# A change to a kernel

A Trainium2 kernel in raw Bass. Each change is traced through the code before it is run; then its result is given, and at the end why.

## The inputs

From the reference program:

~~~python
D_MODEL = 1024
BATCH = 1
SEQ = 256
DEPTH = 2
ATTN_HEAD_DIM = 64
ATTN_HEADS = D_MODEL // (2 * ATTN_HEAD_DIM)
ATTN_WIDTH = ATTN_HEADS * 2 * ATTN_HEAD_DIM
Q_BLOCK = 128
NUM_BUCKETS = 32
MAX_EXACT = NUM_BUCKETS // 2
MAX_DISTANCE = 128
SSD_D_INNER = 2 * D_MODEL
SSD_HEAD_DIM = 64
SSD_HEADS = SSD_D_INNER // SSD_HEAD_DIM
SSD_GROUPS = 4
SSD_D_STATE = 128
SSD_CONV = 4
SSD_CHUNK = 128
SSD_CONV_DIM = SSD_D_INNER + 2 * SSD_GROUPS * SSD_D_STATE
SSD_IN_DIM = 2 * SSD_D_INNER + 2 * SSD_GROUPS * SSD_D_STATE + SSD_HEADS
FFN_DIM = D_MODEL * 7 // 2
N_EXPERTS = 8
TOP_K = 2
NORM_EPS = 1e-6
kernel_name = "hybrid_diffattn_ssd_moe"
_drawn_inputs = setup_inputs
def setup_inputs(seed: int = 0) -> dict:
    key = jax.random.key(seed)
    ks = iter(jax.random.split(key, 40))
    n_even = (DEPTH + 1) // 2
    n_odd = DEPTH // 2
    def nrm(shape, scale):
        return jax.random.normal(next(ks), shape, jnp.float32) * scale
    def gain(shape):
        return 1.0 + nrm(shape, 0.02)
    dt0 = jnp.exp(jax.random.uniform(next(ks), (n_odd, SSD_HEADS), jnp.float32)
                  * (math.log(0.1) - math.log(0.001)) + math.log(0.001))
    dt_bias = dt0 + jnp.log(-jnp.expm1(-dt0))
    a_log = jnp.log(jax.random.uniform(next(ks), (n_odd, SSD_HEADS), jnp.float32, minval=1.0, maxval=16.0))
    return {
        "x": nrm((BATCH, SEQ, D_MODEL), 1.0),
        "rel_bias": nrm((NUM_BUCKETS, ATTN_HEADS), 0.5),
        "norm_mix": gain((DEPTH, D_MODEL)),
        "norm_ffn": gain((DEPTH, D_MODEL)),
        "attn_w_in": nrm((n_even, D_MODEL, 3 * ATTN_WIDTH), D_MODEL ** -0.5),
        "attn_q_gain": gain((n_even, ATTN_HEAD_DIM)),
        "attn_k_gain": gain((n_even, ATTN_HEAD_DIM)),
        "attn_lambda": nrm((n_even, 4, ATTN_HEAD_DIM), 0.1),
        "attn_subln": gain((n_even, 2 * ATTN_HEAD_DIM)),
        "attn_w_out": nrm((n_even, ATTN_WIDTH, D_MODEL), ATTN_WIDTH ** -0.5),
        "ffn_w_gate": nrm((n_even, D_MODEL, FFN_DIM), D_MODEL ** -0.5),
        "ffn_w_up": nrm((n_even, D_MODEL, FFN_DIM), D_MODEL ** -0.5),
        "ffn_w_down": nrm((n_even, FFN_DIM, D_MODEL), FFN_DIM ** -0.5),
        "ssd_w_in": nrm((n_odd, D_MODEL, SSD_IN_DIM), D_MODEL ** -0.5),
        "ssd_conv_w": nrm((n_odd, SSD_CONV, SSD_CONV_DIM), SSD_CONV ** -0.5),
        "ssd_conv_b": nrm((n_odd, SSD_CONV_DIM), 0.02),
        "ssd_dt_bias": dt_bias,
        "ssd_a_log": a_log,
        "ssd_d": gain((n_odd, SSD_HEADS)),
        "ssd_norm": gain((n_odd, SSD_D_INNER)),
        "ssd_w_out": nrm((n_odd, SSD_D_INNER, D_MODEL), SSD_D_INNER ** -0.5),
        "moe_router": nrm((n_odd, D_MODEL, N_EXPERTS), D_MODEL ** -0.5),
        "moe_w_gate": nrm((n_odd, N_EXPERTS, D_MODEL, FFN_DIM), D_MODEL ** -0.5),
        "moe_w_up": nrm((n_odd, N_EXPERTS, D_MODEL, FFN_DIM), D_MODEL ** -0.5),
        "moe_w_down": nrm((n_odd, N_EXPERTS, FFN_DIM, D_MODEL), FFN_DIM ** -0.5),
    }
def setup_inputs(seed=0):
    import zlib
    import numpy as np
    out = dict(_drawn_inputs(seed))
    spreads = {}
    factors = {}
    for name, (base, spread) in spreads.items():
        noise = np.random.default_rng([zlib.crc32(name.encode()), seed]).standard_normal(out[name].shape)
        drawn = base * np.exp(spread * noise) if base else spread * noise
        out[name] = __import__('jax').numpy.asarray(drawn.astype(out[name].dtype))
    for name, factor in factors.items():
        out[name] = (out[name] * factor).astype(out[name].dtype)
    return out
~~~

## The kernel

This version passes the check below. Parts that the changes do not touch are left out, as marked.

~~~python
import math
from contextlib import ExitStack
import numpy as np
import concourse.bass as bass
from concourse import mybir
F32 = mybir.dt.float32
F32R = mybir.dt.float32r
I32 = mybir.dt.int32
ALU = mybir.AluOpType
ACT = mybir.ActivationFunctionType
AX_X = mybir.AxisListType.X
P = 128
D = 1024
KD = D // P
T = 256
TT = T // P
# ... lines 17 to 26 left out
SLOTS = 96
# ... lines 28 to 34 left out
RING = 7
# ... lines 36 to 38 left out
SLOT = 4096
# ... lines 40 to 46 left out
NCONST = _at
NORM_MIX, NORM_FFN, CONV_B, SSD_NORM, SUBLN, Q_GAIN, K_GAIN = 0, 16, 32, 56, 72, 73, 74
# ... lines 49 to 85 left out
class Chain:
    def __init__(self, eng, sem):
        self.eng, self.sem, self.n = eng, sem, 0
    def link(self, ins):
        self.n += 1
        ins.then_inc(self.sem, 1)
        self.eng.wait_ge(self.sem, self.n)
class Banks:
    def __init__(self, full, free, tile_end):
        self.full, self.free, self.tile_end = full, free, tile_end
        self.count, self.fulls = [0] * 8, [0] * 8
        self.at = {}
    def plan(self, name, bank, tile=None):
        self.at[name] = (bank, self.count[bank], self.fulls[bank], tile)
        self.count[bank] += 1
        self.fulls[bank] += tile is None
    def claim(self, pe, name):
        b, k = self.at[name][:2]
        if k:
            pe.wait_ge(self.free[b], k)
    def finish(self, ins, name):
        assert self.at[name][3] is None
        ins.then_inc(self.full[self.at[name][0]], 1)
    def ready(self, eng, name):
        b, _, k, tile = self.at[name]
        if tile:
            self.tile_end(eng, tile)
        else:
            eng.wait_ge(self.full[b], k + 1)
    def release(self, ins, name):
        ins.then_inc(self.free[self.at[name][0]], 1)
    def released(self, eng, name):
        b, k = self.at[name][:2]
        eng.wait_ge(self.free[b], k + 1)
# ... lines 120 to 149 left out
        tiles += [("gate", c), ("up", c)]
        if c:
            tiles.append(("down", c - 1))
    tiles.append(("down", NC_F - 1))
    return tiles
def hybrid_trunk(nc, x, rel_bias, norm_mix, norm_ffn, attn_w_in, attn_q_gain, attn_k_gain, attn_lambda,
# ... lines 156 to 160 left out
    ND = len(DT)
    ET = expert_tiles()
    EXPERT = {name: m for m, name in enumerate(ET)}
    NE = len(ET)
    assert NE % RING == 0
    with ExitStack() as ctx:
        def sb(name, shape, dt=F32):
            return ctx.enter_context(nc.sbuf_tensor(name, shape, dt))
        def sem(name):
            return ctx.enter_context(nc.semaphore(name))
        cst = sb("cst", [P, NCONST])
        colA = sb("colA", [P, 96])
        colB = sb("colB", [P, 80])
# ... lines 174 to 189 left out
        hTg = act_parts(2048, 2, KD, SLOTS)
        ehidT = act_parts(2048 + 1536, 2, 2, 4, SLOTS)
        HEAD = KD * T
        SLOT_AT = 4 * HEAD
        mem = sb("mem", [P, SLOT_AT + RING * SLOT])
# ... lines 195 to 200 left out
        def carve(spec, region, at, end):
            got = []
            for shape in spec:
                n = int(np.prod(shape))
                v = region[:, at:at + n]
                if len(shape) > 1:
                    names = " ".join("abc"[:len(shape)])
                    v = v.rearrange(f"p ({names}) -> p {names}", **{"abc"[i]: s for i, s in enumerate(shape)})
                got.append(v)
                at += n
            assert at <= end, (at, end)
            return got
        LAYER = (mem, 2 * HEAD, SLOT_AT + 3 * SLOT)
        qT, kT, V, oT, bias, A, L, lam_in, st, sqb, rq = carve(
            [(HEADS, T), (HEADS, T), (TT, D), (HEADS, T), (HEADS, T), (2, 384), (2, 2 * 384), (4 * HD,), (2, 16),
             (2, 512), (2, 512)], *LAYER)
        hid, sg = carve([(2, 4 * T), (4, 512)], *LAYER)
        hid = hid.rearrange("p b (f t) -> p b f t", f=4)
        (xsT, BT, CT, xd, xw, Bn, cbm, stS, dec, eC, cvb, wdt, dtv, dta, da, acs, w0, alog, rg) = carve(
            [(16, T), (4, T), (4, T), (2, 2 * 512), (2, 512), (2, P), (2, 2 * P), (2, 512), (4, 512), (2, 512),
             (2, 512), (KD, SH), (TT, SH), (TT, SH), (TT, SH), (TT, SH), (SH,), (2, SH), (2, T)], *LAYER)
        zr = slot_mem(3).rearrange("p (b t) -> p b t", b=16)
        xr = dec[:, 0:2, :]
        xin = slot_mem(3)[:, 0:TT * D].rearrange("p (a b) -> p a b", a=TT)
        hankel = slot_mem(3)[:, TT * D:SLOT].rearrange("p (h t) -> p h t", h=HEADS)
        AT = slot_mem(3)[:, 0:HEADS * 384].rearrange("p (h n) -> p h n", h=HEADS)
        onehot, ubias = tables[0:BUCKETS + 1, 0:NDIST], tables[0:HEADS, 384:384 + NDIST]
# ... lines 228 to 234 stand in the diff
        next_token, this_token = flag[0:SLOTS, 2:3], flag[0:SLOTS, 3:4]
        next_weight, this_weight = small[0:SLOTS, 41:42], small[0:SLOTS, 42:43]
        next_rate, this_rate = small[0:SLOTS, 43:44], small[0:SLOTS, 44:45]
        squared = small[:, 46:48]
# ... lines 239 to 245 left out
        def expert_landed(eng, tile, job):
            m = EXPERT[tile]
# ... lines 248 to 253 left out
        def C(name, n=P):
            a, b = CONSTS[name]
            return cst[0:n, a:b]
        bank = [ctx.enter_context(nc.psum_tensor(f"bank{b}", [P, 512], F32)) for b in range(8)]
        full = [sem(f"full{b}") for b in range(8)]
        free = [sem(f"free{b}") for b in range(8)]
        w_hi, w_lo = sem("w_hi"), sem("w_lo")
        w_used = sem("w_used")
        def dense_tile_end(eng, tile):
            eng.wait_ge(w_used, 4 * DENSE[tile] + 4)
        B = Banks(full, free, dense_tile_end)
# ... lines 265 to 271 left out
        for at in range(28):
# ... lines 273 to 287 left out
            if at % 4 == 0 and at < 24:
                t = at // 4
                for hf in range(2):
                    if t < 4:
                        B.plan(("qk", 2 * t + hf), 2 * (t % 2) + hf, ("attn_k" if t % 2 else "attn_q", t // 2))
                    else:
                        B.plan(("v", 2 * t - 8 + hf), 2 * (t % 2) + hf, ("attn_v", t - 4))
        for b in range(4):
            B.plan(("attn_acc", b), b, ("attn_out", 1) if b == 3 else None)
        B.plan(("ms", 1), 0)
        for c in range(NC_F):
            for hf in range(2):
                B.plan(("g", c, hf), 4 + hf, ("ffn_gate", c)), B.plan(("u", c, hf), 6 + hf, ("ffn_up", c))
        for b in range(4):
            B.plan(("ffn_acc", b), b, ("ffn_down", NC_F - 1) if b == 3 else None)
        B.plan(("ms", 2), 0), B.plan("dt", 1), B.plan("acs", 2)
        for i in range(12):
            B.plan(("conv", i), 4 + i % 4, CONV_TILES[i // 2])
        for g in range(GROUPS):
            B.plan(("xn", g, 0), 1), B.plan(("cb", g), 0), B.plan(("xn", g, 1), 2)
            B.plan(("z", g, 0), 0, ("ssd_z", g)), B.plan(("z", g, 1), 3, ("ssd_z", g))
            B.plan(("state", g), 1)
            for half in range(2):
                for c in range(TT):
                    B.plan(("ab", g, half, c), 4 + 2 * half + c)
            for half in range(2):
                B.plan(("y", g, half), 1 + half)
        for g in range(GROUPS):
            B.plan(("y_ms", g), 4 + g)
        for b in range(4):
            B.plan(("ssd_acc", b), b, ("ssd_out", 3) if b == 3 else None)
        XNAT_BANK = {0: 5, 2: 6, 1: 7, 3: 0}
# ... lines 320 to 326 stand in the diff
            J.plan(("g", c), c % 2), J.plan(("hidT", c), 6)
        J.plan(("gather", 0), 1), J.plan(("gather", 1), 3)
        J.plan("list", 7)
        USES = list(J.count)
        BASE = list(dense_uses)
        FULL_BASE = list(B.fulls)
        for b in (1, 3):
            BASE[b] += 1
            FULL_BASE[b] += 1
        WQ = 4 * ND
        EXPERT_BUFFER = [SPLITS] + [(WQ - SPLITS + i) % SPLITS for i in range(SPLITS)]
        def tile_finished(eng, tile, job):
            eng.wait_ge(w_used, job * 4 * NE + (WQ + 4 * EXPERT[tile] + 4))
        def job_ready(eng, name, job):
            b = J.at[name][0]
            alone = [n for n, (bb, *_) in J.at.items() if bb == b and n[0] != "g"]
            eng.wait_ge(full[b], job * len(alone) + (FULL_BASE[b] + alone.index(name) + 1))
        def job_claim(eng, name, job):
            b, k = J.at[name][:2]
            eng.wait_ge(free[b], job * USES[b] + (BASE[b] + k))
        def job_released(eng, name, job):
            b, k = J.at[name][:2]
            eng.wait_ge(free[b], job * USES[b] + (BASE[b] + k + 1))
        def gather_ready(eng, half, job):
            b = 1 + 2 * half
            assert USES[3] == 1 and FULL_BASE[b]
            eng.wait_ge(full[b], job + FULL_BASE[b])
# ... lines 354 to 362 left out
        in_ident, in_mix = sem("in_ident"), sem("in_mix")
        in_first = [sem(f"in_first{q}") for q in range(4)]
        qk_done = sem("qk_done")
        gate_silu_done, gate_scaled = sem("gate_silu_done"), sem("gate_scaled")
# ... lines 367 to 373 stand in the diff
        qk_sq, qk_rstd = sem("qk_sq"), sem("qk_rstd")
        lam_dot, lam_exp, lam_ready = sem("lam_dot"), sem("lam_exp"), sem("lam_ready")
        logit_ready, p_ready, attn_ready = sem("logit_ready"), sem("p_ready"), sem("attn_ready")
        o_sq, o_rstd, o_ready, o_hi, o_lo = sem("o_sq"), sem("o_rstd"), sem("o_ready"), sem("o_hi"), sem("o_lo")
# ... lines 378 to 385 left out
        place_ready = sem("place_ready")
# ... lines 387 to 389 left out
        hg_hi = sem("hg_hi")
# ... lines 391 to 399 left out
        SOURCE = {
            "attn_q": lambda t: cols(attn_w_in[0], 512 * t), "attn_k": lambda t: cols(attn_w_in[0], D + 512 * t),
# ... lines 402 to 424 left out
        def _(sp):
# ... lines 426 to 450 left out
            def job_tiles(e, job, first):
                for m, (kind, c) in enumerate(ET):
                    slot = EXPERT_SLOT[m % RING]
                    if not first or m >= RING:
                        sp.wait_ge(w_lo, job * 4 * NE + (WQ + 4 * (m - RING + 1)))
# ... lines 456 to 472 left out
        def _(pool):
# ... lines 474 to 498 left out
            def scale_z(g):
                for hf in range(2):
                    B.released(pool, ("z", g, hf))
# ... lines 502 to 505 left out
            pool.dma_start(gain_row[:, :], norm_ffn[1:2, :].broadcast_to([P, D])).then_inc(in_gain_row, 16)
            pool.wait_ge(w0_ready, 1)
            for g in range(GROUPS):
                B.released(pool, ("xn", g, 0))
# ... lines 510 to 517 left out
                for half in range(2):
                    B.released(pool, ("ab", g, half, 1))
                    nc.gpsimd.tensor_tensor(eC[:, half, :].rearrange("p (h l) -> p h l", l=P),
                                            eC[:, half, :].rearrange("p (h l) -> p h l", l=P),
                                            CT[:, g, P:T].unsqueeze(1).broadcast_to([P, 4, P]),
                                            ALU.mult).then_inc(ce_ready, 1)
            scale_z(GROUPS - 1)
# ... lines 525 to 536 stand in the diff
            pool.wait_ge(summed, 16)
            def add_rows(job):
                pool.wait_ge(y_ready_e, 2 * (job + 2))
                if job:
                    pool.wait_ge(summed, 16 * (job + 1))
                pool.indirect_dma_start(out[0], bass.IndirectOffsetOnAxis(this_token, 0), ynat[0:SLOTS, :], None,
                                        compute_op=ALU.add).then_inc(summed, 16)
            def fetch_rows(job):
# ... lines 545 to 547 left out
                pool.indirect_dma_start(hrow[0:SLOTS, :], None, h_rows, bass.IndirectOffsetOnAxis(next_token, 0))\
                    .then_inc(in_hrow, 16)
            def jobs(first, end):
                for job in range(first, end):
# ... lines 552 to 567 left out
        def _(pe):
            def mm(o, lhsT, rhs, start, stop, shared=False):
                return nc.tensor.matmul(o, lhsT, rhs, start=start, stop=stop, skip_group_check=shared)
# ... lines 571 to 601 left out
            def project(tile, banks, q, fresh=None):
# ... lines 603 to 611 left out
                last.then_inc(w_used, 1)
            def down(acc, tile, first, last_tile):
# ... lines 614 to 618 left out
                for q in range(4):
# ... lines 620 to 633 left out
                    last.then_inc(w_used, 1)
# ... lines 635 to 693 left out
            for t in range(6):
                tile = DT[t]
                for q in range(4):
# ... lines 697 to 702 left out
                    else:
# ... lines 704 to 712 left out
                        last.then_inc(w_used, 1)
# ... lines 714 to 756 left out
                        B.finish(nc.tensor.transpose(bank[0][:, T:T + P], BT[:, g, 0:P], C("ident")), ("cb", g))
# ... lines 758 to 771 left out
            for g in range(GROUPS):
# ... lines 773 to 791 left out
                B.released(pe, ("xn", g, 1))
                B.released(pe, ("state", g))
                for half in range(2):
                    B.claim(pe, ("y", g, half))
                    pe.wait_ge(m_ready, 4 * g + 2 * half + 2)
                    pe.wait_ge(ce_ready, 2 * g + half + 1)
                    for q in range(4):
                        o = bank[1 + half][HD * (q % 2):HD * (q % 2 + 1), (q // 2) * T:(q // 2 + 1) * T]
                        ch = (4 * half + q) * HD
                        mm(o[:, 0:P], xd[:, g % 2, ch:ch + HD], dec[:, 2 * half, q * P:(q + 1) * P], True, True)
                        mm(o[:, P:T], xd[:, g % 2, 512 + ch:512 + ch + HD], dec[:, 2 * half + 1, q * P:(q + 1) * P],
                           True, False)
                        last = mm(o[:, P:T], stS[:, g % 2, ch:ch + HD], eC[:, half, q * P:(q + 1) * P], False, True)
                    B.finish(last, ("y", g, half))
            for g in range(GROUPS):
                B.claim(pe, ("y_ms", g))
                pe.wait_ge(y_sq, g + 1)
                for b in range(4):
                    last = mm(bank[4 + g][:, 0:T], C("mean_g"), zr[:, 4 * g + b, :], b == 0, b == 3)
                B.finish(last, ("y_ms", g))
            for g in range(GROUPS):
                down("ssd_acc", ("ssd_out", g), g == 0, g == 3)
            pe.wait_ge(router_ready, 1)
            B.claim(pe, "logits")
            for b in range(4):
                B.released(pe, ("ssd_acc", b))
                for k in (2 * b, 2 * b + 1):
                    for tt in range(TT):
# ... lines 820 to 835 stand in the diff
            mm(bank[2][:, 0:2 * E], C("before"), sel[:, 0:2 * E], True, False)
# ... lines 837 to 855 stand in the diff
                    last = mm(bank[7][0:SLOTS, 0:JOBS + 2], Pm[:, tt, :], cj[:, tt, :], tt == 0, tt == 1)
                return last
            def first_list():
                pe.wait_ge(table_ready, 1)
                B.claim(pe, "list0")
                B.finish(slot_list(), "list0")
            def turn_rows(job):
                pe.wait_ge(in_hrow, job * 16 + 16)
                for half in range(2):
                    b = 1 + 2 * half
                    for q in range(4):
                        d = 4 * half + q
                        last = nc.tensor.transpose(bank[b][:, q * SLOTS:(q + 1) * SLOTS],
                                                   hrow[0:SLOTS, d * P:(d + 1) * P], cst[0:SLOTS, 0:SLOTS])
                    last.then_inc(full[b], 1)
            def job_body(job, first=False):
                def split_products(tile, act, o, first, last_one, between=None):
                    m = EXPERT[tile]
                    for q in range(4):
                        if between:
                            between(q)
                        pe.wait_ge(w_lo, job * 4 * NE + (WQ + 4 * m + q + 1))
                        buf = EXPERT_BUFFER[q % EXPERT_SPLITS]
                        for j in range(2):
                            w_h, w_l = (wsplit[:, buf, part, j * 512:(j + 1) * 512] for part in range(2))
                            mm(o(j), act(q, j, 0), w_h, first(q, j), False)
                            mm(o(j), act(q, j, 1), w_h, False, False)
                            last = mm(o(j), act(q, j, 0), w_l, False, last_one(q, j))
                        last.then_inc(w_used, 1)
                def projected(kind, c, b, between=None):
                    if kind == "gate":
                        job_claim(pe, ("g", c), job)
                    split_products((kind, c), lambda q, j, part: hTg[:, part, 2 * q + j, :],
                                   lambda j: bank[b][0:SLOTS, :],
                                   lambda q, j: q == 0 and j == 0, lambda q, j: q == 3 and j == 1, between)
                def down_chunk(c, between=None):
# ... lines 892 to 894 left out
                    split_products(("down", c), lambda q, j, part: ehidT[:, c % 2, part, q, :],
                                   lambda j: bank[4 + j][0:SLOTS, :],
                                   lambda q, j: c == 0 and q == 0, lambda q, j: c == NC_F - 1 and q == 3, between)
                def turn_hidden(c):
                    job_claim(pe, ("hidT", c), job)
                    pe.wait_ge(hid_ready, job * NC_F + (c + 1))
                    for j in range(4):
                        last = nc.tensor.transpose(bank[6][:, j * SLOTS:(j + 1) * SLOTS], ehid[0:SLOTS, j * P:(j + 1) * P],
                                                   cst[0:SLOTS, 0:SLOTS])
                    last.then_inc(full[6], 1)
# ... lines 905 to 920 stand in the diff
                        slot_list().then_inc(full[7], 1)
                    if 0 < c < NC_F - 1:
                        down_chunk(c - 1)
                def finish_hidden(q):
                    if q == 2:
                        turn_hidden(NC_F - 1)
                    if q == 3:
                        job_claim(pe, ("gather", 0), job)
                        job_claim(pe, ("gather", 1), job)
# ... lines 930 to 941 left out
        def _(act):
            chain = Chain(act, act_step)
            fn = nc.scalar.activation
            act.dma_start(cst[:, 0:P], const[:, 0:P]).then_inc(in_ident, 16)
            act.dma_start(rows[0:16, 1, :], norm_mix.rearrange("i (b p) -> (i b) p", p=P)).then_inc(in_mix, 16)
            act.dma_start(cst[:, P:NCONST], const[:, P:NCONST]).then_inc(in_const, 16)
# ... lines 948 to 957 left out
            def squares(n):
                for b in range(4):
                    B.released(act, (SUMMED[n], b))
                    fn(hT[:, 2 * b:2 * b + 2, :], xT[:, 2 * b:2 * b + 2, :], ACT.Square).then_inc(sq_ready, 1)
            def token_rms(n, width):
# ... lines 963 to 967 left out
                fn(rstd[:, 0:width], rstd[:, 0:width], ACT.Exp, scale=-0.5).then_inc(rstd_ready, 1)
            def split(n, q):
# ... lines 970 to 974 left out
                if i >= SPLITS:
                    act.wait_ge(w_used, i - SPLITS + 1)
# ... lines 977 to 983 left out
            def copy_v(t):
                for tt in range(TT):
                    B.ready(act, ("v", 2 * t + tt))
                    act.wait_ge(rstd_ready, 1)
                    B.release(fn(V[:, tt, t * 512:(t + 1) * 512], bank[2 * t + tt][:, :], ACT.Identity,
                                 scale=rstd[:, T + tt:T + tt + 1]), ("v", 2 * t + tt))
            def attention(at):
                if at in SQUARES_AT:
                    for hf in range(2):
# ... lines 993 to 996 left out
                        fn(sqb[:, hf, :].rearrange("p (a t) -> p a t", a=2), qk_at(i), ACT.Square).then_inc(qk_sq, 1)
# ... lines 998 to 1003 left out
                if at in QK_MEAN_AT:
                    for hf in range(2):
# ... lines 1006 to 1011 left out
                        fn(rq[:, hf, :], rq[:, hf, :], ACT.Exp, scale=-0.5).then_inc(qk_rstd, 1)
# ... lines 1013 to 1026 left out
                if at in VALUES_AT:
                    b = VALUES_AT[at]
                    B.ready(act, ("o", b))
                    fn(hT[:, 2 * b:2 * b + 2, :], bank[VALUES_BANK[b]][:, :], ACT.Square).then_inc(o_sq, 1)
                if at in O_MEAN_AT:
# ... lines 1032 to 1035 left out
                    fn(hT[:, 2 * b:2 * b + 2, :], hT[:, 2 * b:2 * b + 2, :], ACT.Exp, scale=-0.5).then_inc(o_rstd, 1)
# ... lines 1037 to 1041 left out
            def silu_gate(c):
                for hf in range(2):
                    B.released(act, ("g", c, hf))
                    fn(sg[:, 2 * (c % 2) + hf, :], sg[:, 2 * (c % 2) + hf, :], ACT.Silu).then_inc(gate_silu_done, 1)
# ... lines 1046 to 1061 left out
            def conv_silu(k):
# ... lines 1063 to 1065 left out
                fn(dest[:, at:at + 2, :], cvb[:, k % 2, :], ACT.Silu).then_inc(conv_out, 1)
            def ssd_decays():
                act.wait_ge(in_dt, 48)
                fn(alog[:, 0, :], alog[:, 0, :], ACT.Exp).then_inc(a_exp, 1)
                act.wait_ge(sp_abs, 1)
                chain.link(fn(dta[:, :, :], dta[:, :, :], ACT.Exp, scale=-1.0))
                fn(dta[:, :, :], dta[:, :, :], ACT.Ln, bias=C("one")).then_inc(sp_ln, 1)
            def core(g):
# ... lines 1074 to 1077 left out
                for half in range(2):
                    for c in range(TT):
# ... lines 1080 to 1083 left out
                        fn(dec[:, 2 * half + c, :], dec[:, 2 * half + c, :], ACT.Exp).then_inc(dec_ready, 1)
# ... lines 1085 to 1093 left out
            def gate_silu(groups):
                for g in groups:
                    act.wait_ge(z_scaled, 2 * g + 2)
                    fn(zr[:, 4 * g:4 * g + 4, :], zr[:, 4 * g:4 * g + 4, :], ACT.Silu).then_inc(z_silu, 1)
            def gated_squares(groups):
                for g in groups:
                    act.wait_ge(gated, g + 1)
                    fn(zr[:, 4 * g:4 * g + 4, :], xsT[:, 4 * g:4 * g + 4, :], ACT.Square).then_inc(y_sq, 1)
            def y_rms(g):
# ... lines 1103 to 1107 left out
                fn(rg[:, g % 2, :], rg[:, g % 2, :], ACT.Exp, scale=-0.5).then_inc(y_rstd, 1)
# ... lines 1109 to 1126 left out
            for n, (kind, t) in enumerate(DT):
# ... lines 1128 to 1146 left out
                if before in CONV_TILES:
                    i = CONV_TILES.index(before)
                    if i == 2:
                        act.wait_ge(w0_arg, 1)
                        fn(w0, w0, ACT.Exp).then_inc(w0_ready, 1)
# ... lines 1152 to 1194 left out
                if n == 0:
                    act.wait_ge(lam_dot, 2)
                    fn(small[:, 22:24], small[:, 20:22], ACT.Exp).then_inc(lam_exp, 1)
# ... lines 1198 to 1201 left out
                if before in CONV_TILES and before != ("ssd_b", 0):
                    conv_silu(2 * CONV_TILES.index(before))
# ... lines 1204 to 1210 left out
            def router_turns():
                for i, b in XNAT_BANK.items():
                    B.ready(act, ("xnat", i))
                    B.release(nc.scalar.copy(xnat[:, i // 2, (i % 2) * 512:(i % 2 + 1) * 512], bank[b][:, :]), ("xnat", i))
                for tt in range(TT):
                    B.released(act, ("xnat", 2 * tt))
# ... lines 1217 to 1231 stand in the diff
                act.wait_ge(top_diff, 1)
                fn(tw[:, 1, 0:TT], tw[:, 0, 0:TT], ACT.Exp).then_inc(top_exp, 1)
                nc.scalar.preload_act_table(ACT.Silu)
            def gathered(job):
                for half in range(2):
                    gather_ready(act, half, job)
                    nc.scalar.copy(hTg[:, 0, 4 * half:4 * half + 4, :], bank[1 + 2 * half][:, 0:4 * SLOTS])\
                        .then_inc(hg_hi, 1)
            def copy_result(job):
                act.wait_ge(w_used, job * 4 * NE + WQ)
                act.wait_ge(this_ready, job + 1)
                for half in range(2):
                    fn(ynat[0:SLOTS, half * 512:(half + 1) * 512], bank[4 + half][0:SLOTS, :], ACT.Identity,
                       scale=this_weight).then_inc(y_ready_e, 1)
            def job_body(job, first=False):
                def split(tile):
                    w = expert_landed(act, tile, job)
# ... lines 1249 to 1260 stand in the diff
                for tile in ET:
                    kind, c = tile
                    split(tile)
# ... lines 1264 to 1278 stand in the diff
                            copy_result(job)
            job_body(0, True)
            with act.Fori(1, E) as job:
                job_body(job)
# ... lines 1283 to 1289 left out
        def _(dve):
            chain = Chain(dve, dve_step)
            link = chain.link
            V_ = nc.vector
            tt_, ts_, stt = V_.tensor_tensor, V_.tensor_scalar, V_.scalar_tensor_tensor
            for i in range(4):
                B.ready(dve, ("x", i))
                B.release(V_.tensor_copy(xT[:, 2 * i:2 * i + 2, :], bank[4 + i][:, :]), ("x", i))
            def bias_and_skip_tables():
# ... lines 1299 to 1301 left out
                ts_(small[0:SH, 0:16], C("pair_of", SH), small[0:SH, 16:17], None, ALU.mult).then_inc(relb_set, 1)
# ... lines 1303 to 1336 left out
            def split(n, q):
# ... lines 1338 to 1346 left out
                tt_(lo, quarter(w, q), hi.bitcast(F32), ALU.subtract).then_inc(w_lo, 1)
            def input_lo(tile, src):
                place, i = row_input(tile)
                dve.wait_ge(in_hi, i + 1)
                tt_(place[:, 1], src, place[:, 0].bitcast(F32), ALU.subtract).then_inc(in_lo, 1)
# ... lines 1352 to 1355 left out
            def attention(at):
# ... lines 1357 to 1411 left out
                if at in O_SCALE_AT:
                    b = O_SCALE_AT[at]
                    pair = slice(2 * b, 2 * b + 2)
# ... lines 1415 to 1423 left out
                    tt_(place[:, 1], oT[:, pair, :], place[:, 0].bitcast(F32), ALU.subtract).then_inc(o_lo, 1)
# ... lines 1425 to 1481 left out
            def core_inputs(g):
                for c in range(TT):
# ... lines 1484 to 1490 left out
                    if c == 0:
# ... lines 1492 to 1494 left out
                        tt_(cbm[:, g % 2, :].rearrange("p (c l) -> p c l", l=P),
                            bank[0][:, 0:T].rearrange("p (c l) -> p c l", l=P),
                            C("upto").unsqueeze(1).broadcast_to([P, TT, P]), ALU.mult).then_inc(cbm_ready, 1)
# ... lines 1498 to 1530 left out
            def gate(groups):
# ... lines 1532 to 1632 left out
            def first_lo(q):
                w = expert_landed(dve, ET[0], 0)
                dve.wait_ge(w_hi, WQ + q + 1)
                hi, lo = (wsplit[:, EXPERT_BUFFER[q], part, :].rearrange("p (k n) -> p k n", n=w.shape[2])
                          for part in range(2))
                tt_(lo, quarter(w, q), hi.bitcast(F32), ALU.subtract).then_inc(w_lo, 1)
# ... lines 1639 to 1661 left out
            tt_(sel, oh1, oh2, ALU.add).then_inc(sel_ready, 1)
# ... lines 1663 to 1678 left out
            def pass_places():
                link(V_.tensor_reduce(tw[:, 0, E:E + 1], bank[2][:, 2 * E:3 * E], AX_X, ALU.max))
                B.release(ts_(flag[:, 0:1], tw[:, 0, E:E + 1], float(SLOTS), None, ALU.is_gt), "rank")
                B.released(dve, "rank")
# ... lines 1683 to 1686 left out
            def rated_difference():
                dve.wait_ge(token_rate, 1)
                tt_(tw[:, 0, 0:TT], tw[:, 0, 0:TT], rate, ALU.mult).then_inc(top_diff, 1)
            def later_places():
                for p in range(1, PASSES):
                    later = rj[:, :, p * E:(p + 1) * E]
                    link(ts_(under, place, float(p * SLOTS), float(T), ALU.is_lt, ALU.mult))
                    link(stt(out=later, in0=place, scalar=-float(p * SLOTS), in1=under, op0=ALU.add, op1=ALU.add))
                V_.memset(rj[:, :, JOBS:JOBS + 1], -1.0)
            def two_weights():
                dve.wait_ge(top_exp, 1)
                link(ts_(den, tw[:, 1, 0:TT], 1.0, None, ALU.add))
                link(V_.reciprocal(w1, den))
                link(tt_(w1, w1, rate, ALU.mult))
                link(tt_(w2, w1, tw[:, 1, 0:TT], ALU.mult))
            def combined_weights():
                tt_(comb, oh1, w1.unsqueeze(2).broadcast_to([P, TT, E]), ALU.mult)
                link(tt_(tmp, oh2, w2.unsqueeze(2).broadcast_to([P, TT, E]), ALU.mult))
                link(tt_(comb, comb, tmp, ALU.add))
                V_.tensor_copy(cj[:, :, 1:1 + E], comb)
                for p in range(1, PASSES):
                    link(ts_(under, place, float(p * SLOTS), None, ALU.is_ge))
# ... lines 1709 to 1725 stand in the diff
                V_.tensor_copy(next_token, bank[7][0:SLOTS, 0:1])
                B.release(V_.tensor_copy(next_weight, bank[7][0:SLOTS, 1:2]), "list0")
                B.released(dve, "list0")
                V_.tensor_copy(small[:, 31:32], small[:, 24:25]).then_inc(list_ready, 1)
            def take_rate(job):
                dve.wait_ge(list_ready, job + 1)
                V_.tensor_copy(this_rate, next_rate).then_inc(rate_ready, 1)
# ... lines 1733 to 1739 stand in the diff
                        ALU.subtract).then_inc(free[b], 1)
            def take_list(job):
                dve.wait_ge(summed, job * 16 + 16)
                dve.wait_ge(list_ready, job + 1)
                V_.tensor_copy(this_token, next_token)
                V_.tensor_copy(this_weight, next_weight).then_inc(this_ready, 1)
            def next_list(job):
                job_ready(dve, "list", job)
                dve.wait_ge(this_ready, job + 2)
                dve.wait_ge(rate_ready, job + 1)
                V_.tensor_copy(next_rate, bank[7][0:SLOTS, JOBS + 1:JOBS + 2])
                V_.tensor_copy(next_token, bank[7][0:SLOTS, 0:1])
# ... lines 1752 to 1757 stand in the diff
                    for q in range(4):
                        if tile == ET[0] and q == 1:
# ... lines 1760 to 1767 stand in the diff
                        dve.wait_ge(w_hi, job * 4 * NE + (WQ + n + 1))
                        hi, lo = (wsplit[:, EXPERT_BUFFER[n % EXPERT_SPLITS], part, :].rearrange("p (k n) -> p k n", n=w.shape[2])
                                  for part in range(2))
                        tt_(lo, quarter(w, q), hi.bitcast(F32), ALU.subtract).then_inc(w_lo, 1)
                def hidden(c):
                    job_released(dve, ("g", c), job)
                    tile_finished(dve, ("up", c), job)
                    if c:
                        job_ready(dve, ("hidT", c - 1), job)
                    tt_(ehid[0:SLOTS, :], esg[0:SLOTS, c % 2, :], bank[2 + c % 2][0:SLOTS, :], ALU.mult)\
                        .then_inc(hid_ready, 1)
                def hidden_lo(c):
                    dve.wait_ge(hid_hi, job * NC_F + (c + 1))
                    tt_(ehidT[:, c % 2, 1, :, :], bank[6][:, 0:4 * SLOTS].rearrange("p (k n) -> p k n", k=4),
                        ehidT[:, c % 2, 0, :, :].bitcast(F32), ALU.subtract).then_inc(free[6], 1)
                for tile in ET:
                    kind, c = tile
# ... lines 1785 to 1792 stand in the diff
                        hidden_lo(c - 1)
                    if tile == ("up", 1):
                        take_list(job)
                        places(job + 1)
                    if tile == ("up", 3):
                        next_list(job)
                    if tile == ("gate", 1):
                        hidden(0)
                    elif kind == "down" and c < NC_F - 1:
                        hidden(c + 1)
# ... lines 1803 to 1813 stand in the diff
            more = dve.value_load(flag[0:1, 0:1], min_val=0, max_val=1)
            with dve.If(more > 0):
                with dve.Fori(E, JOBS) as job:
                    job_body(job)
# ... lines 1818 to 1821 left out
def kernel(**inputs):
# ... lines 1823 to 1830 left out
    args.append(nc.dram_tensor("out", (1, T, D), F32, kind="ExternalOutput").ap())
# ... lines 1832 to 1834 left out
~~~

## The check

Each version is built for the chip and then run in the instruction-level simulator with its race detector on. The run must end, and the outputs must be finite and agree with the reference within bounds. A version can fail by a data race, a semaphore race, a deadlock, NaN or inf, wrong values, a read of memory that it has not written, or a refusal by the build. The simulator fills memory that was never written with NaN and refuses most reads of bytes that still belong to an earlier tile.

## Change 1, to the kernel above

~~~diff
--- before.py
+++ after.py
@@ -228,7 +228,7 @@
         scratch = nc.dram_tensor("bias_by_distance", (HEADS, 512), F32).ap()
         h_rows = nc.dram_tensor("h_rows", (T, D), F32).ap()
         xnat, hnat = carve([(TT, D), (TT, D)], mem, 2 * HEAD, SLOT_AT)
-        ehid, esg, Pm, ynat, gain_row = carve([(512,), (2, 512), (TT, SLOTS), (D,), (D,)], mem, 0, 2 * HEAD)
+        ehid, esg, ynat, Pm, gain_row = carve([(512,), (2, 512), (D,), (TT, SLOTS), (D,)], mem, 0, 2 * HEAD)
         hrow = hnat[:, 0, :]
         lg, oh, tw, rj, cj, router = carve(
             [(TT, E), (4, TT * E), (12, TT * E), (TT, JOBS + 1), (TT, JOBS + 2), (KD, E)], tables, 0, 768)
@@ -320,7 +320,7 @@
         B.plan("logits", 4)
         for i, b in XNAT_BANK.items():
             B.plan(("xnat", i), b)
-        B.plan("rank", 2), B.plan("list0", 7)
+        B.plan("rank", 2), B.plan(("gather", 2), 5), B.plan(("gather", 3), 6), B.plan("list0", 7)
         dense_uses = list(B.count)
         J = Banks(full, free, None)
         for c in range(NC_F):
@@ -367,7 +367,7 @@
         wdt_ready = sem("wdt_ready")
         taps_done = sem("taps_done")
         router_ready, in_gain_row, rows_ready = sem("router_ready"), sem("in_gain_row"), sem("rows_ready")
-        token_rate, rate_ready = sem("token_rate"), sem("rate_ready")
+        token_rate, rate_ready, squares_ready = sem("token_rate"), sem("rate_ready"), sem("squares_ready")
         z_scaled = sem("z_scaled")
         rstd_ready = sem("rstd_ready")
         h_ready = sem("h_ready")
@@ -525,12 +525,6 @@
             for i in XNAT_BANK:
                 B.released(pool, ("xnat", i))
             pool.dma_start(out[0].rearrange("(a p) n -> p a n", p=P), xnat[:, :, :]).then_inc(summed, 16)
-            pool.wait_ge(in_gain_row, 16)
-            pool.wait_ge(w_used, WQ + 4 * EXPERT["gate", 2])
-            for i in XNAT_BANK:
-                at = (slice(None), i // 2, slice((i % 2) * 512, (i % 2 + 1) * 512))
-                nc.gpsimd.tensor_tensor(hnat[at], xnat[at], gain_row[:, (i % 2) * 512:(i % 2 + 1) * 512],
-                                        ALU.mult).then_inc(rows_ready, 1)
             pool.wait_ge(rows_ready, 4)
             pool.dma_start(h_rows.rearrange("(a p) n -> p a n", p=P), hnat[:, :, :]).then_inc(in_h_rows, 16)
             pool.wait_ge(in_h_rows, 16)
@@ -820,16 +814,14 @@
                         last = mm(bank[4][:, tt * E:(tt + 1) * E], xT[:, k, tt * P:(tt + 1) * P], router[:, k, :],
                                   k == 0 and tt == 0, k == KD - 1 and tt == TT - 1, True)
             B.finish(last, "logits")
-            for i in XNAT_BANK:
+            def turn_x(i):
                 B.claim(pe, ("xnat", i))
                 for k in range(4):
                     last = nc.tensor.transpose(bank[XNAT_BANK[i]][:, k * P:(k + 1) * P],
                                                xT[:, 4 * (i % 2) + k, (i // 2) * P:(i // 2 + 1) * P], C("ident"))
                 B.finish(last, ("xnat", i))
-            def keep_busy(n):
-                for _ in range(n):
-                    mm(bank[3][:, 0:T], C("ident"), cst[:, 0:T], True, True)
-            keep_busy(2)
+            for i in (0, 2, 1):
+                turn_x(i)
             B.claim(pe, "rank")
             pe.wait_ge(sel_ready, 1)
             sel = oh[:, 2, :]
@@ -837,19 +829,23 @@
             mm(bank[2][:, E:2 * E], C("ones"), sel[:, 0:E], False, True)
             mm(bank[2][:, 2 * E:3 * E], C("ones"), sel[:, 0:E], True, False)
             B.finish(mm(bank[2][:, 2 * E:3 * E], C("ones"), sel[:, E:2 * E], False, True), "rank")
-            keep_busy(2)
+            turn_x(3)
             def gather_first():
                 pe.wait_ge(place_ready, 1)
-                for half in range(2):
-                    b = 1 + 2 * half
+                for pair, b in enumerate((1, 3, 5, 6)):
+                    if pair >= 2:
+                        B.claim(pe, ("gather", pair))
                     for tt in range(TT):
-                        B.released(pe, ("xnat", 2 * tt + half))
-                    for q in range(4):
-                        d = 4 * half + q
+                        B.released(pe, ("xnat", 2 * tt + pair // 2))
+                    for j in range(2):
+                        d = 2 * pair + j
                         for tt in range(TT):
-                            last = mm(bank[b][:, q * SLOTS:(q + 1) * SLOTS], xnat[:, tt, d * P:(d + 1) * P],
+                            last = mm(bank[b][:, j * SLOTS:(j + 1) * SLOTS], xnat[:, tt, d * P:(d + 1) * P],
                                       Pm[:, tt, :], tt == 0, tt == 1)
-                    last.then_inc(full[b], 1)
+                    if pair >= 2:
+                        B.finish(last, ("gather", pair))
+                    else:
+                        last.then_inc(full[b], 1)
             gather_first()
             def slot_list():
                 for tt in range(TT):
@@ -905,16 +901,21 @@
                 def half_gathered(q):
                     if q % 2 == 0:
                         pe.wait_ge(free[1 + q], job * USES[1 + q] + BASE[1 + q])
-                def list_inside(q):
+                def pair_gathered(q):
+                    if q < 2:
+                        pe.wait_ge(free[1 + 2 * q], BASE[1 + 2 * q])
+                    else:
+                        B.released(pe, ("gather", q))
+                def rank_read(q):
                     if q == 0:
                         B.released(pe, "rank")
-                    if q == 2:
-                        first_list()
                 for c in range(NC_F):
-                    projected("gate", c, c % 2, None if c else half_gathered)
+                    projected("gate", c, c % 2, None if c else pair_gathered if first else half_gathered)
                     if c:
                         turn_hidden(c - 1)
-                    projected("up", c, 2 + c % 2, list_inside if first and c == 0 else None)
+                    projected("up", c, 2 + c % 2, rank_read if first and c == 0 else None)
+                    if first and c == 0:
+                        first_list()
                     if c == 2:
                         job_claim(pe, "list", job)
                         pe.wait_ge(place_ready, job + 2)
@@ -1217,15 +1218,20 @@
                     B.released(act, ("xnat", 2 * tt + 1))
                     last = fn((esg[:, :, :].rearrange("p a n -> p (a n)"), ynat)[tt], xnat[:, tt, :], ACT.Square,
                               accum_out=squared[:, tt:tt + 1])
-                chain.link(last)
+                last.then_inc(squares_ready, 1)
+            def token_rates():
+                act.wait_ge(squares_ready, 1)
                 chain.link(fn(squared, squared, ACT.Ln, bias=C("eps"), scale=1.0 / D))
                 fn(cj[:, :, JOBS + 1], squared, ACT.Exp, scale=-0.5).then_inc(token_rate, 1)
             def gathered_first():
-                for half in range(2):
-                    gather_ready(act, half, 0)
-                    for q in range(4):
-                        d = 4 * half + q
-                        last = fn(hTg[:, 0, d, :], bank[1 + 2 * half][:, q * SLOTS:(q + 1) * SLOTS], ACT.Identity,
+                for pair, b in enumerate((1, 3, 5, 6)):
+                    if pair < 2:
+                        gather_ready(act, pair, 0)
+                    else:
+                        B.ready(act, ("gather", pair))
+                    for j in range(2):
+                        d = 2 * pair + j
+                        last = fn(hTg[:, 0, d, :], bank[b][:, j * SLOTS:(j + 1) * SLOTS], ACT.Identity,
                                   scale=colB[:, NORM_FFN + KD + d:NORM_FFN + KD + d + 1])
                     last.then_inc(hg_hi, 1)
             def second_weight():
@@ -1249,12 +1255,20 @@
                     for q in range(4):
                         if tile == ET[0] and q == 1 and not first:
                             gathered(job)
+                        if first and tile == ("gate", 1) and q == 3:
+                            silu(0)
                         if tile == ET[-1] and q == 2:
                             hidden_hi(NC_F - 1)
                         n = 4 * EXPERT[tile] + q
                         act.wait_ge(w_used, job * 4 * NE + (WQ + n - EXPERT_SPLITS + 1))
                         nc.scalar.copy(wsplit[:, EXPERT_BUFFER[n % EXPERT_SPLITS], 0, :].rearrange("p (k n) -> p k n", n=w.shape[2]),
                                        quarter(w, q)).then_inc(w_hi, 1)
+                def silu(c):
+                    tile_finished(act, ("gate", c), job)
+                    if c == 0:
+                        act.wait_ge(rate_ready, job + 1)
+                    fn(esg[0:SLOTS, c % 2, :], bank[c % 2][0:SLOTS, :], ACT.Silu, scale=this_rate)\
+                        .then_inc(free[c % 2], 1)
                 def hidden_hi(c):
                     job_ready(act, ("hidT", c), job)
                     nc.scalar.copy(ehidT[:, c % 2, 0, :, :], bank[6][:, 0:4 * SLOTS]).then_inc(hid_hi, 1)
@@ -1264,15 +1278,13 @@
                     if kind == "up":
                         if c:
                             hidden_hi(c - 1)
-                        tile_finished(act, ("gate", c), job)
-                        if c == 0:
-                            act.wait_ge(rate_ready, job + 1)
-                        fn(esg[0:SLOTS, c % 2, :], bank[c % 2][0:SLOTS, :], ACT.Silu, scale=this_rate)\
-                            .then_inc(free[c % 2], 1)
+                        if c or not first:
+                            silu(c)
                     if tile == ("gate", 0):
                         if first:
                             router_turns()
                             gathered_first()
+                            token_rates()
                             second_weight()
                             nc.scalar.copy(small[:, 32:33], small[:, 24:25]).then_inc(y_ready_e, 2)
                         else:
@@ -1709,17 +1721,28 @@
                     link(tt_(cj[:, :, 1 + p * E:1 + (p + 1) * E], comb, under, ALU.mult))
                 V_.memset(this_weight, 0.0).then_inc(this_ready, 1)
                 V_.tensor_copy(cj[:, :, 0:1], C("token").unsqueeze(2)).then_inc(table_ready, 1)
-            def gathered_first():
-                for half in range(2):
-                    gather_ready(dve, half, 0)
-                    dve.wait_ge(hg_hi, half + 1)
-                    b = 1 + 2 * half
-                    for q in range(4):
-                        d = 4 * half + q
-                        last = stt(out=hTg[:, 1, d, :], in0=bank[b][:, q * SLOTS:(q + 1) * SLOTS],
-                                   scalar=colB[:, NORM_FFN + KD + d:NORM_FFN + KD + d + 1],
-                                   in1=hTg[:, 0, d, :].bitcast(F32), op0=ALU.mult, op1=ALU.subtract)
+            def gathered_first(pair):
+                b = (1, 3, 5, 6)[pair]
+                if pair < 2:
+                    gather_ready(dve, pair, 0)
+                else:
+                    B.ready(dve, ("gather", pair))
+                dve.wait_ge(hg_hi, pair + 1)
+                for j in range(2):
+                    d = 2 * pair + j
+                    last = stt(out=hTg[:, 1, d, :], in0=bank[b][:, j * SLOTS:(j + 1) * SLOTS],
+                               scalar=colB[:, NORM_FFN + KD + d:NORM_FFN + KD + d + 1],
+                               in1=hTg[:, 0, d, :].bitcast(F32), op0=ALU.mult, op1=ALU.subtract)
+                if pair < 2:
                     last.then_inc(free[b], 1)
+                else:
+                    B.release(last, ("gather", pair))
+            def weigh_rows(n):
+                dve.wait_ge(in_gain_row, 16)
+                i = list(XNAT_BANK)[n]
+                B.released(dve, ("xnat", i))
+                at = (slice(None), i // 2, slice((i % 2) * 512, (i % 2 + 1) * 512))
+                tt_(hnat[at], xnat[at], gain_row[:, (i % 2) * 512:(i % 2 + 1) * 512], ALU.mult).then_inc(rows_ready, 1)
             def first_list():
                 B.ready(dve, "list0")
                 V_.tensor_copy(this_rate, bank[7][0:SLOTS, JOBS + 1:JOBS + 2]).then_inc(rate_ready, 1)
@@ -1733,7 +1756,7 @@
             def gathered(job):
                 for half in range(2):
                     gather_ready(dve, half, job)
-                    dve.wait_ge(hg_hi, job * 2 + (half + 1))
+                    dve.wait_ge(hg_hi, job * 2 + (half + 3))
                     b = 1 + 2 * half
                     o = hTg[:, :, 4 * half:4 * half + 4, :]
                     tt_(o[:, 1], bank[b][:, 0:4 * SLOTS].rearrange("p (k n) -> p k n", k=4), o[:, 0].bitcast(F32),
@@ -1752,6 +1775,7 @@
                 V_.tensor_copy(next_weight, bank[7][0:SLOTS, bass.ds(job + 2, 1)]).then_inc(free[7], 1)
                 job_released(dve, "list", job)
                 V_.tensor_copy(small[:, 31:32], small[:, 24:25]).then_inc(list_ready, 1)
+            WEIGH_AT = [("gate", 1), ("up", 1), ("down", 0), ("gate", 2)]
             def job_body(job, first=False):
                 def split(tile):
                     w = expert_landed(dve, tile, job)
@@ -1760,8 +1784,10 @@
                             gathered(job)
                         if first and tile == ("up", 0) and q == 1:
                             two_weights()
-                        if first and tile == ("up", 0) and q == 2:
+                        if first and tile == ("up", 0) and q == 3:
                             combined_weights()
+                        if first and tile == ("gate", 1) and q == 2:
+                            first_list()
                         if tile == ET[-1] and q == 2:
                             hidden_lo(NC_F - 1)
                         n = 4 * EXPERT[tile] + q
@@ -1785,8 +1811,10 @@
                     if first and tile == ET[0]:
                         continue
                     split(tile)
-                    if first and tile == ("up", 0):
-                        first_list()
+                    if first and tile in WEIGH_AT:
+                        weigh_rows(WEIGH_AT.index(tile))
+                    if first and tile == ("down", 1):
+                        later_places()
                     if tile == ET[0]:
                         take_rate(job)
                     if kind == "up" and c:
@@ -1803,11 +1831,13 @@
             places(0)
             pass_places()
             first_lo(1)
+            gathered_first(0)
+            gathered_first(1)
             first_lo(2)
+            gathered_first(2)
+            gathered_first(3)
+            first_lo(3)
             rated_difference()
-            gathered_first()
-            first_lo(3)
-            later_places()
             job_body(0, True)
             with dve.Fori(1, E) as job:
                 job_body(job)
~~~

### Trace

1. Hunks in order.
 - Carve: `ynat` and `Pm` swap places.
 - Plan: `("gather", 2)` on bank 5, `("gather", 3)` on bank 6.
 - New semaphore `squares_ready`.
 - Pool: the `hnat` products and two waits go.
 - PE: `turn_x` in order 0, 2, 1, then 3 after the rank matmuls; `keep_busy` goes.
 - PE: the first gather spreads over banks 1, 3, 5, 6; `pair_gathered`, `rank_read`; `first_list` moves after up 0.
 - ACT: `token_rates` after the gather copies; four `hg_hi` increments; `silu(0)` moves into the gate 1 split.
 - DVE: per-pair `gathered_first`, `weigh_rows`, offset 3 on `hg_hi`, moved `combined_weights`, `first_list`, `later_places`.

2. Carve. HEAD = 8·256 = 2048, end 4096. Now `ehid` is 0–512, `esg` 512–1536, `ynat` 1536–2560, `Pm` 2560–2752, `gain_row` 2752–3776. `gain_row` keeps its address, so its early load is untouched. The lines defining xT and hT are left out. `gain_row` is loaded while xT must still hold the residual, so xT is most likely the low 2048 columns. Does moving turn 3 let something overwrite xT early? Old `Pm` at 1536 would have lain there; new `Pm` at 2560 does not. `esg` and `ynat` are written by the Squares in `router_turns`, after `B.ready(act, ("xnat", i))` has run for all four i, including 3. PE has then finished reading xT.

3. `Pm` over the old hT bytes: DVE writes it in `places(0)`, after the rank result, so after logits and after all four `ssd_acc` releases. Those bytes were inside the old `ynat` (1728–2752), written by the Squares in the same phase. No printed reader of hT remains there.

4. Counts for banks 5 and 6. Uses before gather: bank 5 has xnat 0, bank 6 has xnat 2. `B.claim(pe, ("gather", 2))` waits on the ACT release of xnat 0. `dense_uses` and `B.fulls` are copied after the new plans, so BASE and FULL_BASE each grow by one on 5 and 6. PE does `B.finish` once per pair (full +1), DVE `B.release` once (free +1). Then hidT 0 claims free[6] ≥ BASE[6] and its readers want full[6] ≥ FULL_BASE[6]+1. These agree. Banks 1 and 3 keep the raw `then_inc(full[b], 1)` and `then_inc(free[b], 1)`, matched by the `+= 1` loop.

5. Gather indices. Pair 0: bank 1, d 0,1; pair 1: bank 3, d 2,3; pair 2: bank 5, d 4,5; pair 3: bank 6, d 6,7. The released xnat is 2·tt + pair//2, that is 0,2 then 1,3, which hold those columns. `split_products` at quarter q reads hTg 2q, 2q+1, exactly pair q, and `pair_gathered(q)` waits on that pair's DVE release. Could the second `start=True` in a bank spoil the first group? The PSUM page of the Trainium skill says `first_mm` clears bits and not data; group j=0 has finished both tt before j=1 starts, so its sums stay. Only 192 columns are written and read per bank.

6. Collisions. DVE waits `hg_hi >= pair + 1` before reading a bank, so ACT has left it; ACT's next bank is another one. Bank 5 goes to the down accumulator later: the claim lines of `down_chunk` are left out, but PE has already waited on the gather 2 release, which follows both reads. Bank 0 holds xnat 3; gate 0 claims free[0] ≥ BASE[0], which includes its release.

7. Does the late turn 3 close a cycle? ACT waits on turn 3; PE is behind `sel_ready`; DVE's printed chain to it comes from logits, with some selection lines left out. `token_rate` is first awaited in `rated_difference`, after it. ACT performs its four gate 0 copies before `router_turns`; the last needs w_used ≥ WQ+3−EXPERT_SPLITS+1, and `EXPERT_BUFFER` has SPLITS+1 entries, of which `first_lo(3)` indexes [3]. That order of ACT is unchanged. DVE then runs lo 1, pairs 0 and 1, lo 2, pairs 2 and 3, lo 3; each waits only on PE's gather, ACT's copy or w_hi already issued. `rated_difference` waits `token_rate`, which ACT issues after its four pairs. `second_weight` then gets `top_diff`. No cycle here.

8. Up 0 and gate 1 by hand. DVE up 0: q=1 `two_weights` waits `top_exp`; q=3 `combined_weights` gives `table_ready`, before the w_lo of n=7. PE finishes up 0 after n=7, then `first_list` finds `table_ready` 1 and writes bank 7, whose xnat 1 is released. DVE gate 1: n=8, 9 follow w_hi. At q=2 `first_list` needs list0 only, which does not need n=10. It sets `rate_ready`. ACT issues n=10 (w_used ≥ WQ+7), then at q=3 `silu(0)` waits w_used ≥ WQ+4 and `rate_ready` 1; both come. It increments free[0] once; the branch `if c or not first` leaves out the call after up 0. DVE `hidden(0)` after gate 1 then sees free[0], and PE's `turn_hidden(0)` after gate 1 sees `hid_ready`. Does the gate 1 claim hang? It waits free[1] ≥ BASE[1], met by pair 0.

9. `hg_hi`: the first job gives 4. Job 1 half 0 wants 2+0+3 = 5, half 1 wants 6; job 7 half 1 wants 14+4 = 18 = 4+14. The counts agree.

10. `weigh_rows`: the tile order is gate0, up0, gate1, up1, down0, gate2, up2, down1. n = 0..3 fire after gate1, up1, down0, gate2, giving xnat 0, 2, 1, 3 and `rows_ready` 4. Pool waits 4 before the store. The removed `in_gain_row` wait is now on DVE before each product; the xnat order is by `B.released(dve, ...)`. The removed w_used wait: did it protect `hnat` (6144–8192)? Under it lay `xsT` (4096–8192), whose users precede logits, which DVE has already passed. Pool's out store only reads xnat. `hrow` is overwritten by a fetch only after `in_h_rows`. The operands are plain [128, 512] SBUF views, legal for VectorE.

11. `later_places` after down 1. Reader of its columns: `places(job + 1)`, job 0 at up 1, uses column 1, in pass 0. The first later column is 8, in job 7. `under` is rewritten by its own linked op after `combined_weights` has linked its use. `place` must be unchanged: printed `combined_weights` only reads it; the body of `places` is left out. The unlinked memset of the last rj column is far ahead of its reader, with w_lo → PE → w_used → w_hi round trips between.

12. ACT squares: `last.then_inc(squares_ready, 1)` with `act.wait_ge(squares_ready, 1)` in `token_rates` replaces the link; it is the same completion signal on the second Square, before `Ln` reads `squared`. `cj[:, :, JOBS + 1]` is written before `table_ready` through `token_rate` on DVE.

13. Weighing. No counted wait is unmet and no moved access is found unordered. The riskiest new access is the DVE write of `hnat` without Pool's old w_used wait; what closes it is that DVE's logits-derived work follows the last use of `xsT`, with `B.released(dve, ("xnat", i))` covering the source. Next is bank 6 passing from gather 3 to hidT, closed by `BASE = list(dense_uses)` taken after the new plan. Unseen bodies leave a small doubt. The forecast is a pass.

Verdict before the run: it passes the check (chance of passing: 86 in 100).

### Result

The version passed the check. It also gave the right result on a Trainium2 chip.

## Why change 1 passed

A near version failed with a data race:

~~~text
RaceCondition: Single-core race (core 0)
WRITE(mem) without proper synchronization with prior op READ(mem) which is PE instruction #4428, but this WRITE is only synchronized with PE instructions through #4425.
Prior Instruction I-5896 :  PE Matmult out=[dt.float32@bank0_set+256:[[512, 128], [1, 128]]] in=[dt.float32@cst_set:[[1404, 128], [1, 128]], dt.float32@mem_set+1664:[[36864, 128], [1, 128]]] start_tensor_calc=True stop_tensor_calc=True is_transpose=True tile_size=(128, 128) tile_position=(0, 0) 
[cut]
~~~

From that version to this one:

~~~diff
--- before.py
+++ after.py
@@ -229,5 +229,5 @@
         h_rows = nc.dram_tensor("h_rows", (T, D), F32).ap()
         xnat, hnat = carve([(TT, D), (TT, D)], mem, 2 * HEAD, SLOT_AT)
-        ehid, esg, Pm, ynat, gain_row = carve([(512,), (2, 512), (TT, SLOTS), (D,), (D,)], mem, 0, 2 * HEAD)
+        ehid, esg, ynat, Pm, gain_row = carve([(512,), (2, 512), (D,), (TT, SLOTS), (D,)], mem, 0, 2 * HEAD)
         hrow = hnat[:, 0, :]
         lg, oh, tw, rj, cj, router = carve(
~~~

The weak point is `turn_x(3)`, now issued after the rank matmuls. DVE likely starts placing rows once `B.finish(..., "rank")` arrives (the body of `places` is left out), and that signal no longer covers the four transposes of this turn. What keeps this right is the carve `[(512,), (2, 512), (D,), (TT, SLOTS), (D,)]`: `Pm` sits at 2560–2752.

In the near version `Pm` was at 1536–1728. The message blames a read at `mem_set+1664`, output `bank0_set+256`. Bank 0 holds xnat 3. Offset 256 is k = 2, so the operand is `xT[:, 6, 128:256]`, and 6·256+128 = 1664. This places `xT` at 0–2048. The overlap with `Pm` is 1664–1728. The writer is synchronized only through #4425, likely the last rank matmul; #4428 is then the third transpose of `turn_x(3)`. The cut message does not name the writer. It is likely DVE filling the `tt` = 1 half of `Pm`, 1632–1728.

`esg` and `ynat` still overlap `xT`, but the Squares that write them follow `B.ready(act, ("xnat", i))` for all four i.

The rule comes from the message: a write needs synchronization with the prior read. Before this change, all four turns preceded the rank matmuls in PE order.

The trace in hindsight. The forecast was right. Step 2 decided it: old `Pm` at 1536 lay under `xT`, new `Pm` at 2560 does not, and the Squares wait for all four turns. The carve offsets, the 18 of step 9 and the w_used value WQ+7 of step 8 (EXPERT_SPLITS 4, which the indexings `q % EXPERT_SPLITS` on PE, `n % EXPERT_SPLITS` on ACT and `EXPERT_BUFFER[q]` in `first_lo` together require) recount.

Step 2 guessed `xT` in the low 2048 columns; the near message confirms it. Step 3 rested on the left-out body of `places` for who writes `Pm`, and on an assumed hT there; the pass found no race on those bytes. Step 13 ranked `hnat` as riskiest, while the near run broke at `Pm`. Its w_used doubt and the `later_places` doubt of step 11 are settled for this run.

To carry over. When a PE read is moved behind the matmul whose semaphore releases another engine, list every buffer that engine writes next and compare its carved range with the moved read's operand, since the earlier signal no longer covers that read.
